# A change to a kernel

A Trainium2 kernel in Tile. Each change is traced through the code before it is run; then its result is given, and at the end why.

## The inputs

From the reference program:

~~~python
D_MODEL = 1024
BATCH = 1
SEQ = 512
DEPTH = 2
N_MIXERS = 2
N_A = (DEPTH + 1) // 2
N_B = DEPTH // 2
HG_HEAD_DIM = 128
HG_HEADS = D_MODEL // HG_HEAD_DIM
HG_DIM = HG_HEADS * HG_HEAD_DIM
HG_CHUNK = 64
D_INNER = 2 * D_MODEL
SSM_HEAD_DIM = 64
SSM_HEADS = D_INNER // SSM_HEAD_DIM
SSM_GROUPS = 8
SSM_HPG = SSM_HEADS // SSM_GROUPS
SSM_STATE = 128
SSM_CONV = 5
SSD_CHUNK = 128
GN = SSM_GROUPS * SSM_STATE
CONV_DIM = D_INNER + 2 * GN
B_PROJ = 2 * D_INNER + 2 * GN + 2 * SSM_HEADS
D_FF = ((8 * D_MODEL // 3 + 255) // 256) * 256
FFN_CONV = 3
EPS = 1e-6
kernel_name = "hgrn2_mamba2_convglu_bidir_hybrid"
_first_inputs = setup_inputs
_narrow_inputs = setup_inputs
~~~

The reference program's inputs, by name, type and shape:

~~~text
x: float32 [1, 512, 1024]
norm1_w: float32 [2, 1024]
norm2_w: float32 [2, 1024]
a_w_in: float32 [1, 1024, 5120]
a_lb_logits: float32 [3, 1024]
a_norm_w: float32 [1, 128]
a_w_out: float32 [1, 1024, 1024]
b_w_in: float32 [1, 1024, 6208]
b_conv_w: float32 [1, 5, 4096]
b_conv_b: float32 [1, 4096]
b_dt_bias: float32 [1, 2, 32]
b_a_log: float32 [1, 2, 32]
b_d_skip: float32 [1, 32]
b_norm_w: float32 [1, 2048]
b_w_out: float32 [1, 2048, 1024]
ffn_w_in: float32 [2, 1024, 5632]
ffn_conv_w: float32 [2, 3, 2816]
ffn_conv_b: float32 [2, 2816]
ffn_w_out: float32 [2, 2816, 1024]
final_norm_w: float32 [1024]
~~~

## The kernel

This version passes the check below. Parts that the changes do not touch are left out, as marked.

~~~python
from collections import deque
from contextlib import ExitStack
from itertools import chain
import concourse.bass as bass
import concourse.tile as tile
from concourse import mybir
from concourse._compat import with_exitstack
from concourse.masks import make_identity
F32 = mybir.dt.float32
F32R = mybir.dt.float32r
I32 = mybir.dt.int32
U8 = mybir.dt.uint8
AF = mybir.ActivationFunctionType
ALU = mybir.AluOpType
PSUM = bass.MemoryType.PSUM
DRAM = bass.MemoryType.DRAM
P = 128
Q = 32
T = 512
NB = T // P
D = 1024
ND = D // P
EPS = 1e-6
HGH = 8
DI = 2048
NG = 8
NH = 32
DFF = 2816
NFF = DFF // P
FHALF = (12, 10)
PAIRS = (66, 138, 214, 291)
LEVELS = (0, 5, 18, 32, 45)
ENDS = ((50, 55, 61, 67), (56, 61, 67, 74))
MAMBA = [(c[0], int(c[1:])) for c in "p0 z0 p1 z1 p2 z2 o1 p3 o1 z3 o2 p4 z4 o2 p5 z5 o2 p6 z6 p7 z7 o8".split()]
STEPS = (33, 44, 45, 53, 56, 60, 64, 70, 89)
LATE = {0: 21, 1: 1, 2: 4, 3: 4, 4: 2, 5: 3, 6: 3}
DTCOL = 64
SZ = 3
ARTANH = (0.11619523831039165, 0.1085165786592581, 0.14296291676788242, 0.19999850679099573, 0.33333333668798704)
def fl(t):
    return t.rearrange("p a b -> p (a b)")
def view(ap, offset, dims):
    return bass.AP(tensor=ap.tensor, offset=ap.offset + offset, ap=[ap.ap[0], *dims])
@with_exitstack
def tile_trunk(ctx: ExitStack, tc: tile.TileContext, x, norm1_w, norm2_w, a_w_in, a_lb_logits, a_norm_w, a_w_out,
               b_w_in, b_conv_w, b_conv_b, b_dt_bias, b_a_log, b_d_skip, b_norm_w, b_w_out,
               ffn_w_in, ffn_conv_w, ffn_conv_b, ffn_w_out, final_norm_w, out):
    nc = tc.nc
    V, A, G, PE = nc.vector, nc.scalar, nc.gpsimd, nc.tensor
    cst = ctx.enter_context(tc.tile_pool(name="cst", bufs=1))
    wp = ctx.enter_context(tc.tile_pool(name="wp", bufs=2))
    ps = ctx.enter_context(tc.tile_pool(name="ps", bufs=3, space=PSUM))
    dram = ctx.enter_context(tc.tile_pool(name="dram", bufs=1, space=DRAM))
    def proj_ps():
        return ps.tile([P, T], F32, tag="pp", name="pp", bufs=3)
    def misc_ps():
        return ps.tile([P, T], F32, tag="pm", name="pm", bufs=5)
    ident = cst.tile([P, P], F32, name="ident")
    make_identity(nc, ident)
    ones_r = cst.tile([P, P], F32R, name="ones")
    A.activation(ones_r, ident, AF.Copy, scale=0.0, bias=1.0)
    ones = ones_r.bitcast(F32)
    nhalf = cst.tile([P, NB], F32, name="nhalf")
    A.activation(nhalf, ones[:, 0:NB], AF.Copy, scale=-0.5)
    h = [cst.tile([P, T], F32, name=f"h{d}") for d in range(ND)]
    uhi = [cst.tile([P, T], F32R, name=f"uhi{d}") for d in range(ND)]
    ulo = [cst.tile([P, T], F32R, name=f"ulo{d}") for d in range(ND)]
    rbc = cst.tile([P, T], F32, name="rbc")
    ssum = cst.tile([P, T], F32, name="ssum")
    rtok = cst.tile([P, NB], F32, name="rtok")
    masks = {}
    colp = cst.tile([P, 4, P], F32, name="colp")
    coln = cst.tile([P, 16], F32, name="coln")
    dtbias = cst.tile([P, 1], F32, name="dtbias")
    nega = cst.tile([P, 1], F32, name="nega")
    lb = cst.tile([P, 8], F32, name="lb")
    olb = cst.tile([P, 8], F32, name="olb")
    W_N1 = (4, 0)
    def col(w, i):
        return (coln if w[0] == 4 else colp[:, w[0], :])[:, w[1] + i:w[1] + i + 1]
    def pv(p):
        return p.rearrange("p (a b) -> p a b", b=P)
    def bmask(m):
        return m.unsqueeze(1).to_broadcast([P, NB, m.shape[1]])
    plan, ready = deque(), deque()
    def want(key, parts, nk):
        for k0 in range(0, nk, 4):
            plan.append((key, [x[k0 * P:min(nk, k0 + 4) * P] for x in parts]))
    def want_out(key, w_out, k0, nk):
        for c in range(4):
            want((key, c), [w_out[k0 * P:(k0 + nk) * P, c * 256:(c + 1) * 256]], nk)
    def load(parts):
        nk = parts[0].shape[0] // P
        raw = wp.tile([P, 4, 256], F32, tag="raw", name="raw", bufs=3)
        c0 = 0
        for src in parts:
            n = src.shape[1]
            nc.sync.dma_start(raw[:, :nk, c0:c0 + n], src.rearrange("(k p) c -> p k c", p=P))
            c0 += n
        return raw, nk, c0
    def halves(raw, nk, c0):
        hi = wp.tile([P, 4, 256], F32R, tag="whi", name="whi", bufs=4)
        lo = wp.tile([P, 4, 256], F32R, tag="wlo", name="wlo", bufs=4)
        r = raw[:, :nk, :c0]
        A.copy(hi[:, :nk, :c0], r)
        V.tensor_tensor(lo[:, :nk, :c0], r, hi[:, :nk, :c0].bitcast(F32), ALU.subtract)
        return hi, lo
    def fetch(n):
        while plan and len(ready) < n:
            k, parts = plan.popleft()
            ready.append((k, halves(*load(parts))))
    def take(key, ahead=2):
        got = []
        while (ready or plan) and (ready[0][0] if ready else plan[0][0]) == key:
            if not ready:
                k, parts = plan.popleft()
                ready.append((k, halves(*load(parts))))
            got.append(ready.popleft()[1])
        assert got, key
        fetch(ahead)
        def part(i, k, c0, n=P):
            return got[k // 4][i][:, k % 4, c0:c0 + n]
        return part
    def mm3(dst, lhi, llo, rhi, rlo, start, stop):
        PE.matmul(dst, lhi, rhi, start=start, stop=False)
        PE.matmul(dst, lhi, rlo, start=False, stop=False)
        PE.matmul(dst, llo, rhi, start=False, stop=stop)
    def proj_ch(p, w, c0):
        yield from proj_chs([(p, w, c0)])
    def proj_chs(ps):
        for k in range(ND):
            for p, w, c0 in ps:
                mm3(p, w(0, k, c0), w(1, k, c0), uhi[k], ulo[k], k == 0, k == ND - 1)
            if k % 2:
                yield 2 * len(ps)
    def proj_tok(p, w, blks):
        for i, b in enumerate(blks):
            bs = slice(b * P, b * P + P)
            for k in range(ND):
                mm3(p[:, i * 256:(i + 1) * 256], uhi[k][:, bs], ulo[k][:, bs], w(0, k, 0, 256), w(1, k, 0, 256),
                    k == 0, k == ND - 1)
                if k % 4 == 3:
                    yield 2
    def weave(fill, jobs, t=0):
        todo = sorted(((t, i) for i, (_, times) in enumerate(jobs) for t in times), reverse=True)
        for c in fill:
            t += c
            while todo and todo[-1][0] <= t:
                next(jobs[todo.pop()[1]][0], None)
        while todo:
            next(jobs[todo.pop()[1]][0], None)
    def run(g):
        for _ in g:
            pass
    def prep(d, w, tmp):
        split(d, w, h[d])
        squares(d, tmp)
    def split(d, w, src):
        A.activation(uhi[d], src, AF.Copy, scale=col(w, d))
        V.scalar_tensor_tensor(ulo[d], src, col(w, d), uhi[d].bitcast(F32), ALU.mult, ALU.subtract)
    def squares(d, tmp):
        if d == 0:
            A.activation(ssum, h[d], AF.Square)
        else:
            sq = tmp.tile([P, T], F32, tag="pr", name="sq", bufs=2)
            A.activation(sq, h[d], AF.Square)
            V.tensor_tensor(ssum, ssum, sq, ALU.add)
    def sums():
        pst = misc_ps()
        for b in range(NB):
            for j in range(0, P, Q):
                PE.matmul(pst[j:j + Q, b:b + 1], ssum[:, b * P + j:b * P + j + Q], ones[:, 0:1], start=True, stop=True)
        return pst
    def stats(tmp):
        pst = sums()
        ms = tmp.tile([P, NB], F32, tag="ms", name="ms", bufs=2)
        V.tensor_scalar(ms, pst[:, 0:NB], 1.0 / D, EPS, ALU.mult, ALU.add)
        G.tensor_tensor(rtok, ms, nhalf, ALU.pow)
    def diagonals(tmp):
        hi, lo = (tmp.tile([P, T], F32R, tag="pr", name=n, bufs=2) for n in ("dhi", "dlo"))
        for b in range(NB):
            bs, r = slice(b * P, (b + 1) * P), rtok[:, b:b + 1]
            V.tensor_scalar(hi[:, bs], ident, r, None, ALU.mult)
            V.scalar_tensor_tensor(lo[:, bs], ident, r, hi[:, bs].bitcast(F32), ALU.mult, ALU.subtract)
        return hi, lo
    def spread(dg):
        pb = misc_ps()
        for n, d in enumerate(dg):
            PE.matmul(pb, ones_r, d, start=n == 0, stop=n == 1)
        A.copy(rbc, pb)
    def scales(tmp):
        stats(tmp)
        dg = diagonals(tmp)
        yield
        spread(dg)
        yield
    def out_proj(key, yhi, ylo, after):
        nk = len(yhi)
        for c in range(4):
            w = take((key, c))
            for i in range(2):
                d = 2 * c + i
                p = proj_ps()
                for k in range(nk):
                    mm3(p, w(0, k, i * P), w(1, k, i * P), yhi[k], ylo[k], k == 0, k == nk - 1)
                    if k % 2:
                        yield 2
# ... lines 208 to 216 left out
    def want_ffn(l):
        w_in, f = ffn_w_in[l], 0
        for n in FHALF:
            for f0 in range(f, f + n, 2):
                want((l, "g", f0), [w_in[:, f0 * P:f0 * P + 256]], ND)
                want((l, "v", f0), [w_in[:, DFF + f0 * P:DFF + f0 * P + 256]], ND)
            want_out((l, f), ffn_w_out[l], f, n)
            f += n
# ... lines 225 to 246 left out
    ip = xp_ctx.enter_context(tc.tile_pool(name="inp", bufs=1, reuse_waits="tile"))
    xt = ip.tile([P, 4, NB, 256], F32, name="xt")
    rows = ip.tile([P, 4, P], F32, name="rows")
    n1 = ip.tile([16, P], F32, name="n1")
    nc.scalar.dma_start(n1, norm1_w.rearrange("l (d p) -> (l d) p", p=P))
    def load_x(c):
        nc.sync.dma_start(xt[:, c], x[0, :, c * 256:(c + 1) * 256].rearrange("(b p) f -> p b f", p=P))
    def rowload(g, r, src):
        n = src.shape[0]
        nc.sync.dma_start(rows[r:r + n, g, :], src)
        return (g, r)
    parts = [plan.popleft()[1] for _ in range(4)]
    raws = [None] * 4
    raws[0] = load(parts[0])
    load_x(0)
    load_x(1)
    raws[2] = load(parts[2])
    load_x(2)
    load_x(3)
    raws[1] = load(parts[1])
    W_LB = rowload(0, 24, a_lb_logits.rearrange("l (d p) -> (l d) p", p=P))
    W_N2 = rowload(0, 0, norm2_w.rearrange("l (d p) -> (l d) p", p=P))
    W_FN = rowload(0, 16, final_norm_w.rearrange("(d p) -> d p", p=P))
    W_AN = rowload(0, 48, a_norm_w)
    W_BN = rowload(0, 49, b_norm_w.rearrange("l (d p) -> (l d) p", p=P))
    W_CB = rowload(0, 65, b_conv_b.rearrange("l (d p) -> (l d) p", p=P))
# ... lines 273 to 276 left out
    W_FW = [rowload(2, 32, fw[0]), rowload(3, 0, fw[1])]
    W_FB = rowload(3, 66, ffn_conv_b.rearrange("l (d p) -> (l d) p", p=P))
    for r in (0, 64):
        nc.sync.dma_start(dtbias[r:r + 64], b_dt_bias[0].rearrange("a (b c) -> (a b) c", c=1))
        nc.sync.dma_start(nega[r:r + 64], b_a_log[0].rearrange("a (b c) -> (a b) c", c=1))
    raws[3] = load(parts[3])
    def convcol(tap, i):
        return colp[:, 1 + tap // 4, (tap % 4) * 32 + i:(tap % 4) * 32 + i + 1]
    def first_masks():
        si = ip.tile([P, P], I32, name="si")
        ti = ip.tile([P, P], I32, name="ti")
        G.iota(si, pattern=[[0, P]], base=0, channel_multiplier=1)
        G.iota(ti, pattern=[[1, P]], base=0, channel_multiplier=0)
        xf = ip.tile([P, Q], F32, name="xf")
        ge = ip.tile([P, Q], F32, name="ge")
# ... lines 292 to 296 left out
        masks[0] = cst.tile([P, Q], U8, name="m0")
        V.tensor_scalar(masks[0], xf, 0.0, None, ALU.is_equal)
        for m in (2, 4, 8, 16):
            masks[m] = cst.tile([P, Q], U8, name=f"m{m}")
            V.tensor_scalar(ge, xf, float(m), None, ALU.is_ge)
            V.scalar_tensor_tensor(masks[m], xf, float(2 * m), ge, ALU.is_lt, ALU.mult)
    def params():
        for g, n in enumerate((97, 128, 98, 110)):
            pt = misc_ps()
            PE.transpose(pt[:, :n], rows[:n, g, :], ident[:n, :n])
            V.tensor_copy(colp[:, g, :n], pt[:, :n])
        l0, l1, l2 = (colp[:, 0, W_LB[1] + 8 * i:W_LB[1] + 8 * i + 8] for i in range(3))
        lmx = ip.tile([P, 8], F32, name="lmx")
        lex = ip.tile([P, 3, 8], F32, name="lex")
        lsm = ip.tile([P, 8], F32, name="lsm")
        V.tensor_tensor(lmx, l0, l1, ALU.max)
        V.tensor_tensor(lmx, lmx, l2, ALU.max)
        for i, l in enumerate((l0, l1, l2)):
            V.tensor_tensor(lex[:, i, :], l, lmx, ALU.subtract)
        yield
        A.activation(fl(lex), fl(lex), AF.Exp)
        A.activation(nega, nega, AF.Exp)
        V.tensor_scalar(nega, nega, -1.0, None, ALU.mult)
        V.tensor_tensor(lsm, lex[:, 0, :], lex[:, 1, :], ALU.add)
# ... lines 321 to 325 left out
    def come(*ds):
        for d in ds:
            px[d] = misc_ps()
            for b in range(NB):
                PE.transpose(px[d][:, b * P:(b + 1) * P], xt[:, d // 2, b, (d % 2) * P:(d % 2 + 1) * P], ident)
    def stay(*ds):
        for d in ds:
            V.tensor_copy(h[d], px[d])
    first = [proj_ps(), proj_ps(), proj_ps(), misc_ps()]
    def first_products(t, k0, nk, w):
        for k in range(k0, k0 + nk):
            for i in range(2):
                ws = slice(i * P, (i + 1) * P)
                mm3(first[2 * t + i], w[0][:, k % 4, ws], w[1][:, k % 4, ws], uhi[k], ulo[k], k == 0, k == ND - 1)
    mU = cst.tile([P, P], U8, name="mU")
    with tc.manual_schedule(engines={mybir.EngineType.PE, mybir.EngineType.DVE, mybir.EngineType.Activation}):
        pt = misc_ps()
        for _ in range(16):
            PE.transpose(pt[:, P:2 * P], ident, ident)
        PE.transpose(pt[:, :16], n1, ident[:16, :16])
        for _ in range(8):
            PE.transpose(pt[:, P:2 * P], ident, ident)
        first_masks()
        V.tensor_copy(coln, pt[:, :16])
        w = halves(*raws[0])
        come(0, 1)
# ... lines 352 to 374 left out
        sq = ip.tile([P, 4, 256], F32, name="sq")
        sqs = ip.tile([P, NB], F32, name="sqs")
# ... lines 377 to 381 left out
        ms = ip.tile([P, NB], F32, name="ms")
# ... lines 383 to 389 left out
        for i in range(2):
            for k in range(ND):
                mm3(first[4 + i], w(0, k, i * P), w(1, k, i * P), uhi[k], ulo[k], k == 0, k == ND - 1)
            if i == 0:
                spread(dg)
    xp_ctx.close()
    def hgrn2():
        st = ExitStack()
        pool = st.enter_context(tc.tile_pool(name="hg", bufs=1, reuse_waits="tile"))
        yhi = [pool.tile([P, T], F32R, name=f"yhi{i}") for i in range(HGH)]
        ylo = [pool.tile([P, T], F32R, name=f"ylo{i}") for i in range(HGH)]
        def t2k(tag, bufs, name=None):
            return pool.tile([P, T], F32, tag=tag, name=name or tag, bufs=bufs)
        heads = {}
        def proj_pair(j):
# ... lines 405 to 407 left out
            for i in range(2):
# ... lines 409 to 416 left out
                A.activation(s, t, AF.Sigmoid)
                q.append(t2k("q", 2))
                V.tensor_tensor(q[i], t, s, ALU.mult)
                F.append(pool.tile([P, 2, T], F32, tag="F", name="F", bufs=2))
            def gate(i, dr, w, p=None):
                if p is None:
                    p = proj_ps()
                    yield from proj_ch(p, w, i * P)
                t = t2k("pr", 2)
                V.tensor_tensor(t, p, rbc, ALU.mult)
                A.activation(t, t, AF.Sigmoid)
                hd = 2 * j + i
                V.tensor_scalar(F[i][:, dr, :], t, olb[:, hd:hd + 1], lb[:, hd:hd + 1], ALU.mult, ALU.add)
            wf = take(("a", j, 1)) if j > 0 else None
            for i in range(2):
# ... lines 432 to 436 left out
            v = pool.tile([P, NB, 256], F32, tag="v", name="v", bufs=2)
# ... lines 438 to 447 left out
            for i in range(2):
# ... lines 449 to 453 left out
                A.activation(s, t, AF.Sigmoid)
                g.append(t2k("g", 2))
                V.tensor_tensor(g[i], t, s, ALU.mult)
        def mix(hd):
            q, F, v, g = heads[hd]
            i = hd % 2
            KF, QB, QF, KB = range(4)
            kq = pool.tile([P, 4, T], F32, tag="kq", name="kq", bufs=2)
            A.activation(kq[:, KF, :], F[:, 0, :], AF.Copy, scale=-1.0, bias=1.0)
            A.activation(kq[:, KB, :], F[:, 1, :], AF.Copy, scale=-1.0, bias=1.0)
            V.tensor_tensor(kq[:, QF, :], q, F[:, 0, :], ALU.mult)
            V.tensor_tensor(kq[:, QB, :], q, F[:, 1, :], ALU.mult)
            at0 = t2k("at0", 2)
            atd = pool.tile([P, NB, Q], F32, tag="atd", name="atd", bufs=2)
            def strips(lhs, rhs, p):
                for b in range(NB):
                    for j in range(0, P, Q):
                        PE.matmul(p[j:j + Q, b * Q:(b + 1) * Q], lhs(b * P + j), rhs(b * P + j), start=True, stop=True)
            def pq(p):
                return p.rearrange("p (a b) -> p a b", b=Q)
            def keys(m):
                km = t2k("km", 4)
                A.copy(km.rearrange("p (a b c) -> p a b c", b=2, c=m),
                       view(kq, 0, [[2 * m, T // (2 * m)], [3 * T + m, 2], [1, m]]))
                return lambda o: km[:, o:o + Q]
            def queries(m):
                qm = t2k("qm", 2)
                A.copy(qm.rearrange("p (a b c) -> p a b c", b=2, c=m),
                       view(kq, T, [[2 * m, T // (2 * m)], [T + m, 2], [1, m]]))
                return lambda o: qm[:, o:o + Q]
            def widen(tot, m):
                n2, w = T // (2 * m), T // m
                def tv(half):
                    return view(tot, half, [[w, 2], [2, n2], [0, m]])
                qk2 = view(kq, QF * T + m, [[T, 2], [2 * m, n2], [1, m]])
                kq1 = view(kq, 0, [[T, 2], [2 * m, n2], [1, m]])
                V.tensor_tensor(qk2, qk2, tv(0), ALU.mult)
                V.tensor_tensor(kq1, kq1, tv(1), ALU.mult)
                nt = pool.tile([P, 2, n2], F32, tag=f"tot{m}", name=f"tot{m}", bufs=2 if m > 2 else 1)
                V.tensor_tensor(nt, view(tot, 0, [[w, 2], [2, n2]]), view(tot, 1, [[w, 2], [2, n2]]), ALU.mult)
                return nt
# ... lines 495 to 500 left out
            strips(km, lambda o: view(kq, T + o, [[2, Q // 2], [T + 1, 2], [1, 1]]), pl[:, P:2 * P])
            A.copy(atd, pq(pl[:, P:2 * P]))
            V.copy_predicated(atd, bmask(masks[0]), pq(pl[:, 0:P]))
            tot = widen(F, 1)
# ... lines 505 to 522 left out
            for b in range(NB):
                for j in range(0, P, Q):
                    t = b * P + (j ^ Q)
                    PE.matmul(pl[j:j + Q, t:t + Q], km(b * P + j), qm(t), start=True, stop=True)
            for b in range(NB):
                PE.matmul(pl[0:64, b * P + 64:b * P + 128], kq[:, KF, b * P:b * P + 64],
                          kq[:, QF, b * P + 64:b * P + 128], start=True, stop=True)
                PE.matmul(pl[64:128, b * P:b * P + 64], kq[:, KB, b * P + 64:b * P + 128],
                          kq[:, QB, b * P:b * P + 64], start=True, stop=True)
            for j in range(0, P, Q):
                t = j ^ Q
                A.copy(pv(at0[j:j + Q])[:, :, t:t + Q], pv(pl[j:j + Q])[:, :, t:t + Q])
            A.copy(pv(at0[0:64])[:, :, 64:128], pv(pl[0:64])[:, :, 64:128])
            A.copy(pv(at0[64:128])[:, :, 0:64], pv(pl[64:128])[:, :, 0:64])
            tot = widen(tot, 2 * Q)
            yield
            kt, blocks = [], ((0, 1, 2), (3, 2, 1))
            for a, bl in zip((KF, KB), blocks):
# ... lines 541 to 543 left out
                kt.append(pool.tile([P, 3 * P], F32, tag="kt", name="kt", bufs=2))
                A.copy(kt[-1], pl[:, 0:3 * P])
            yield
            states = {}
            for dr, bl in enumerate(blocks):
                pl = misc_ps()
                for n, b in enumerate(bl):
                    PE.matmul(pl[:, n * P:(n + 1) * P], kt[dr][:, n * P:(n + 1) * P], v[:, b, i * P:(i + 1) * P],
                              start=True, stop=True)
                sd = pool.tile([P, 3, P], F32, tag="sd", name="sd", bufs=2)
                A.copy(sd[:, 0, :], pl[:, 0:P])
                for n in (1, 2):
                    V.scalar_tensor_tensor(sd[:, n, :], sd[:, n - 1, :], tot[:, dr, bl[n]:bl[n] + 1],
                                           pl[:, n * P:(n + 1) * P], ALU.mult, ALU.add)
                for n, b in enumerate(bl):
                    states[dr, b + 1 - 2 * dr] = sd[:, n, :]
            yield
            po = misc_ps()
            for t in range(NB):
                ts = slice(t * P, (t + 1) * P)
                parts = [(at0[:, ts], v[:, t, i * P:(i + 1) * P])]
                parts += [(kq[:, a, ts], states[dr, t]) for dr, a in ((0, QF), (1, QB)) if (dr, t) in states]
                for n, (l, r) in enumerate(parts):
                    PE.matmul(po[:, ts], l, r, start=n == 0, stop=n == len(parts) - 1)
            on, sq = t2k("on", 1), kq[:, KF, :]
            ss = pool.tile([P, NB], F32, tag="ss", name="ss", bufs=2)
# ... lines 570 to 572 left out
            rs = pool.tile([P, NB], F32, tag="rs", name="rs", bufs=2)
# ... lines 574 to 576 left out
            yield
            pt = misc_ps()
            for t in range(NB):
                PE.transpose(pt[:, t * P:(t + 1) * P], on[:, t * P:(t + 1) * P], ident)
            y = on
            V.scalar_tensor_tensor(y, pt, col(W_AN, 0), g[i], ALU.mult, ALU.mult)
            A.copy(yhi[hd], y)
            V.tensor_tensor(ylo[hd], y, yhi[hd].bitcast(F32), ALU.subtract)
            yield
        def fill():
            for j in range(HGH // 2):
                yield from proj_pair(j)
            yield from out_proj("ao0", yhi[:6], ylo[:6], None)
        def both(a, b):
            for _ in LEVELS:
                next(a)
                next(b)
                yield
        jobs = []
        for j, t in enumerate(PAIRS):
            ab = [mix(2 * j + i) for i in range(2)]
            jobs.append((both(*ab), [t + f for f in LEVELS]))
            jobs += [(m, [t + f for f in e]) for m, e in zip(ab, ENDS)]
        with tc.manual_schedule(engines={mybir.EngineType.PE}):
# ... lines 601 to 603 left out
    def ffn(l, last):
        st = ExitStack()
        ypool = st.enter_context(tc.tile_pool(name="fy", bufs=1, reuse_waits="tile"))
        pool = st.enter_context(tc.tile_pool(name="ffn", bufs=1, reuse_waits="tile"))
        gp = [pool.tile([P, T + 2], F32, name=f"gp{i}") for i in range(2)]
# ... lines 609 to 611 left out
        def gate(f, p):
            g = gp[f % 2]
            V.tensor_tensor(g[:, 1:T + 1], p, rbc, ALU.mult)
            c = pool.tile([P, T], F32, tag="c", name="c", bufs=2)
            A.activation(c, g[:, 0:T], AF.Identity, scale=col(W_FW[l], f), bias=col(W_FB, l * NFF + f))
            for k in (1, 2):
                V.scalar_tensor_tensor(c, g[:, k:k + T], col(W_FW[l], k * NFF + f), c, ALU.mult, ALU.add)
            s = pool.tile([P, T], F32, tag="s", name="s", bufs=3)
            A.activation(s, c, AF.Silu)
            V.tensor_tensor(s, s, rbc, ALU.mult)
            return s
        def val(s, p):
            V.tensor_tensor(s, s, p, ALU.mult)
            yh = ypool.tile([P, T], F32R, tag="yh", name="yh", bufs=13)
            yl = ypool.tile([P, T], F32R, tag="yl", name="yl", bufs=13)
            A.copy(yh, s)
            V.tensor_tensor(yl, s, yh.bitcast(F32), ALU.subtract)
            return yh, yl
        def proj(w, i):
            p = proj_ps()
            run(proj_ch(p, w, i * P))
            return p
        f = 0
        for n, out_fn in zip(FHALF, (lambda key, yh, yl, pool: run(out_proj(key, yh, yl, None)), last)):
            ys = []
            f0 = f
            while f < f0 + n:
# ... lines 639 to 650 left out
                for i in range(2):
                    ys.append(val(gs[i], proj(wv, i) if pv[i] is None else pv[i]))
                f += 2
            out_fn((l, f0), [y[0] for y in ys], [y[1] for y in ys], pool)
        st.close()
    def mamba():
        st = ExitStack()
        ypool = st.enter_context(tc.tile_pool(name="my", bufs=1, reuse_waits="tile"))
        pool = st.enter_context(tc.tile_pool(name="mb", bufs=1, reuse_waits="tile"))
        NR = 2 * NH
        H = T // 2
        def t2k(tag, bufs):
            return pool.tile([P, T], F32, tag=tag, name=tag, bufs=bufs)
        col_t = pool.tile([P, NB, NR], F32, name="col_t")
        ec_t = pool.tile([P, NB, NR], F32, name="ec_t")
        dec_t = pool.tile([P, NB, NR], F32, name="dec_t")
        dt_t = pool.tile([P, NB, NR], F32, name="dt_t")
        al_b = pool.tile([P, NR, NB], F32, name="al_b")
        dsk = pool.tile([P, NH], F32, name="dsk")
        ac_d = dram.tile([NR, T], F32, name="ac_d")
        al_d = dram.tile([NR, NB], F32, name="al_d")
        nc.gpsimd.dma_start(dsk, b_d_skip.to_broadcast([P, NH]))
        xp = [pool.tile([P, T + 4], F32, name=f"xp{i}") for i in range(2)]
        for t in xp:
            V.memset(t[:, 0:2], 0.0)
            V.memset(t[:, T + 2:T + 4], 0.0)
        def conv(p, i, ch, tag, bufs):
            t = xp[i % 2]
            V.tensor_tensor(t[:, 2:T + 2], p, rbc, ALU.mult)
            c = t2k(tag, bufs)
            A.activation(c, t[:, 0:T], AF.Identity, scale=convcol(0, ch), bias=col(W_CB, ch))
            for k in range(1, 5):
                V.scalar_tensor_tensor(c, t[:, k:k + T], convcol(k, ch), c, ALU.mult, ALU.add)
            A.activation(c, c, AF.Silu)
            return c
        def r128(tag, bufs=2):
            return t2k(tag, bufs)[:, 0:H]
        def steps(x1):
            bias, na = dtbias, nega
            e, s, s2, acc = r128("sz", SZ), r128("th", 1), r128("pr"), r128("E1")
            V.tensor_scalar(x1, x1, bias, None, ALU.add)
            A.activation(e, x1, AF.Abs)
            A.activation(e, e, AF.Exp, scale=-1.0)
            V.tensor_scalar(s, e, 2.0, None, ALU.add)
            V.reciprocal(s, s)
# ... lines 696 to 703 left out
            V.scalar_tensor_tensor(dt, s, 2.0, x1, ALU.mult, ALU.add)
            la, cu = r128("R", 4), r128("R", 4)
            V.tensor_scalar(la, dt, na, None, ALU.mult)
            V.tensor_scalar(e, dt, 1e-38, None, ALU.max)
            A.activation(e, e, AF.Ln)
            al = pool.tile([P, 2], F32, name="al")
            for r0 in range(0, P, NR):
                fw, bw = slice(r0, r0 + NH), slice(r0 + NH, r0 + NR)
                for b in range(2):
                    bs = slice(b * P, (b + 1) * P)
                    V.tensor_tensor_scan(cu[fw, bs], ones[fw], la[fw, bs], 0.0, ALU.mult, ALU.add)
                    rev = [[-1, P]]
                    V.tensor_tensor_scan(view(cu[bw], b * P + P - 1, rev), ones[bw], view(la[bw], b * P + P - 1, rev),
                                         0.0, ALU.mult, ALU.add)
                V.tensor_copy(al[fw], view(cu[fw], P - 1, [[P, 2]]))
                V.tensor_copy(al[bw], view(cu[bw], 0, [[P, 2]]))
            for i in range(2):
                nc.sync.dma_start(ac_d[:, i * H:(i + 1) * H], cu[i * NR:(i + 1) * NR])
                nc.sync.dma_start(al_d[:, 2 * i:2 * i + 2], al[i * NR:(i + 1) * NR])
            nc.sync.dma_start(al_b, al_d.rearrange("(o a) b -> o a b", o=1).to_broadcast([P, NR, NB]))
            V.tensor_tensor(e, e, cu, ALU.subtract)
            yield
            for src, dst, fn in ((cu, ec_t, AF.Exp), (e, col_t, AF.Copy), (dt, dt_t, AF.Copy)):
                pt = misc_ps()
                for b in range(2):
                    PE.transpose(pt[:, b * P:(b + 1) * P], src[:, b * P:(b + 1) * P], ident)
                A.activation(dst.rearrange("p (i b) r -> p b i r", b=2),
                             pt[:, 0:T // 2].rearrange("p (b i r) -> p b i r", b=2, r=NR), fn)
            V.tensor_tensor(dec_t, col_t, al_b.rearrange("p r b -> p b r"), ALU.add)
            A.activation(fl(dec_t), fl(dec_t), AF.Exp)
            A.activation(fl(al_b), fl(al_b), AF.Exp)
        groups = {}
        def proj_group(g):
            wbc = take(("bc", g))
            r = []
            pbc, bc = [], ((16 + g, "sb", 1), (24 + g, "sc", 2))
            for i in range(2):
                pbc.append(proj_ps())
                if g == 0 and i == 0:
                    pd = proj_ps()
                    wd = take("dt")
                    yield from proj_chs([(pbc[0], wbc, 0), (pd, wd, 0)])
                else:
                    yield from proj_ch(pbc[i], wbc, i * P)
                if g > 0:
                    r.append(conv(pbc[i], i, *bc[i]))
            if g == 0:
                r.append(conv(pbc[0], 0, *bc[0]))
                x1 = r128("cb", 1)
                for n in range(2):
                    rs = slice(n * NR, (n + 1) * NR)
                    hs = slice(n * H, (n + 1) * H)
                    V.tensor_tensor(x1[rs], pd[rs, hs], rbc[rs, hs], ALU.mult)
                r.append(conv(pbc[1], 1, *bc[1]))
            wx = take(("x", g))
            for i in range(2):
                p = proj_ps()
                yield from proj_ch(p, wx, i * P)
                r.append(conv(p, i, 2 * g + i, "sx", 2))
                if g == 0 and i == 0:
                    step0 = steps(x1)
                    next(step0)
                    groups["steps"] = step0
            z = []
            groups[g] = (*r, z)
        def proj_z(g):
            z = groups[g][4]
            wz = take(("z", g))
            for c in range(2):
                p = proj_ps()
                yield from proj_tok(p, wz, (2 * c, 2 * c + 1))
                z.append(t2k("sz", SZ))
                for b in range(2):
                    bs = slice(b * 256, (b + 1) * 256)
                    A.activation(z[c][:, bs], p[:, bs], AF.Silu, scale=rtok[:, 2 * c + b:2 * c + b + 1])
        def h4(ap):
            return ap.rearrange("p n (h e) -> p n h e", e=64)
        def mix(g):
            sb, sc, sx0, sx1, z = groups[g]
            hs = 4 * g
            b_t = pool.tile([P, NB, P], F32, tag="bt", name="bt", bufs=1)
            pt = misc_ps()
            for b in range(NB):
                PE.transpose(pt[:, b * P:(b + 1) * P], sb[:, b * P:(b + 1) * P], ident)
            A.copy(fl(b_t), pt)
            pcb = misc_ps()
            for b in range(NB):
                bs = slice(b * P, (b + 1) * P)
                PE.matmul(pcb[:, bs], sb[:, bs], sc[:, bs], start=True, stop=True)
            cb = t2k("cb", 1)
            A.copy(cb, pcb)
            yield
            x_t = pool.tile([P, NB, 256], F32, tag="xt", name="xt", bufs=1)
            for c in range(2):
                pt = misc_ps()
                for b in range(2):
                    for i, sx in enumerate((sx0, sx1)):
                        o = b * 256 + i * P
                        tb = 2 * c + b
                        PE.transpose(pt[:, o:o + P], sx[:, tb * P:(tb + 1) * P], ident)
                A.copy(fl(x_t[:, 2 * c:2 * c + 2, :]), pt)
            yield
            def hv(t, c0, n, dr):
                return t[:, c0:c0 + n, dr * NH + hs:dr * NH + hs + 4].unsqueeze(3).to_broadcast([P, n, 4, 64])
            def weights(j):
                hd = hs + j
                e2 = []
                for dr in range(2):
                    r = t2k("R", 4)
                    nc.sync.dma_start(r, ac_d[dr * NH + hd:dr * NH + hd + 1, :].to_broadcast([P, T]))
                    e = t2k(f"E{dr}", (5, 2)[dr])
                    for b in range(NB):
                        bs = slice(b * P, (b + 1) * P)
                        A.activation(e[:, bs], r[:, bs], AF.Identity, bias=col_t[:, b, dr * NH + hd:dr * NH + hd + 1])
                    e2.append(e)
                V.copy_predicated(pv(e2[1]), bmask(mU), pv(e2[0]))
                A.activation(e2[1], e2[1], AF.Exp)
                V.tensor_tensor(e2[0], e2[1], cb, ALU.mult)
                return e2[0]
            ws = []
            xds = []
            for dr in range(2):
                xd = pool.tile([P, 3, 256], F32, tag="xd", name="xd", bufs=2)
                V.tensor_tensor(h4(xd), h4(x_t[:, dr:dr + 3, :]), hv(dec_t, dr, 3, dr), ALU.mult)
                xds.append(xd)
            hin = []
            for dr in range(2):
                yield
                hi = pool.tile([P, 3, 256], F32, tag=f"hin{dr}", name="hin", bufs=1)
                pa, pb = misc_ps(), misc_ps()
                order = (0, 1, 2) if dr == 0 else (2, 1, 0)
                dsts = (pa[:, 0:256], pa[:, 256:512], pb[:, 0:256])
                for dst, c in zip(dsts, order):
                    PE.matmul(dst, b_t[:, dr + c, :], xds[dr][:, c, :], start=True, stop=True)
                for n, c in enumerate(order):
                    dst = dsts[n]
                    if n == 0:
                        A.copy(hi[:, c, :], dst)
                    else:
                        prev = order[n - 1]
                        r0 = dr * NH + hs
                        e = al_b[:, r0:r0 + 4, dr + c].unsqueeze(2).to_broadcast([P, 4, 64])
                        V.tensor_tensor(hi[:, c, :].rearrange("p (h e) -> p h e", e=64),
                                        hi[:, prev, :].rearrange("p (h e) -> p h e", e=64), e, ALU.mult)
                        V.tensor_tensor(hi[:, c, :], hi[:, c, :], dst, ALU.add)
                hin.append(hi)
                ws.append(weights(dr))
            cd = pool.tile([P, NB], F32, tag="cd", name="cd", bufs=2)
            th = t2k("th", 1)
            for b in range(NB):
                bs = slice(b * P, (b + 1) * P)
                V.scalar_tensor_tensor(th[:, bs], cb[:, bs], 1.0, ident, ALU.mult, ALU.mult, accum_out=cd[:, b:b + 1])
            dx = pool.tile([P, NB, 4], F32, tag="dx", name="dx", bufs=2)
            V.tensor_tensor(dx, dt_t[:, :, NH + hs:NH + hs + 4], cd.unsqueeze(2).to_broadcast([P, NB, 4]), ALU.mult)
            V.tensor_tensor(dx, dx, dsk[:, hs:hs + 4].unsqueeze(1).to_broadcast([P, NB, 4]), ALU.add)
            y = pool.tile([P, NB, 256], F32, tag="y", name="y", bufs=1)
            V.tensor_tensor(h4(y), h4(x_t), dx.unsqueeze(3).to_broadcast([P, NB, 4, 64]), ALU.mult)
            ws += [weights(j) for j in (2, 3)]
            for dr in range(2):
                yield
                for c0 in (0, 2):
                    cs = [c for c in range(c0, c0 + 2) if (c > 0 if dr == 0 else c < NB - 1)]
                    po = misc_ps()
                    for i, c in enumerate(cs):
                        PE.matmul(po[:, i * 256:(i + 1) * 256], sc[:, c * P:(c + 1) * P],
                                  hin[dr][:, c - 1 if dr == 0 else c, :], start=True, stop=True)
                    k = len(cs)
                    t = t2k("pr", 2)
                    tv = t.rearrange("p (n f) -> p n f", f=256)[:, 0:k, :]
                    V.tensor_tensor(h4(tv), h4(po.rearrange("p (n f) -> p n f", f=256)[:, 0:k, :]),
                                    hv(ec_t, cs[0], k, dr), ALU.mult)
                    V.tensor_tensor(y[:, cs[0]:cs[0] + k, :], y[:, cs[0]:cs[0] + k, :], tv, ALU.add)
            yield
            py = [misc_ps(), misc_ps()]
            for b in range(NB):
                for j in range(4):
                    o = (b % 2) * 256 + j * 64
                    for i in (0, 64):
                        PE.matmul(py[b // 2][i:i + 64, o:o + 64], ws[j][:, b * P + i:b * P + i + 64],
                                  x_t[:, b, j * 64:(j + 1) * 64], start=True, stop=True)
            ss = pool.tile([P, NB], F32, tag="ss", name="ss", bufs=2)
            for c in range(2):
                yv = fl(y[:, 2 * c:2 * c + 2, :])
                V.tensor_tensor(yv, yv, py[c], ALU.add)
                V.tensor_tensor(yv, yv, z[c], ALU.mult)
                for b in range(2):
                    bs = slice(b * 256, (b + 1) * 256)
                    A.activation(z[c][:, bs], yv[:, bs], AF.Square, accum_out=ss[:, 2 * c + b:2 * c + b + 1])
            V.tensor_scalar(ss, ss, 1.0 / 256, EPS, ALU.mult, ALU.add)
            rs = pool.tile([P, NB], F32, tag="rs", name="rs", bufs=2)
            G.tensor_tensor(rs, ss, nhalf, ALU.pow)
            for b in range(NB):
                A.activation(y[:, b, :], y[:, b, :], AF.Copy, scale=rs[:, b:b + 1])
            yield
            yhi, ylo = [], []
            for i in range(2):
                yhi.append(ypool.tile([P, T], F32R, tag="yh", name="yh", bufs=6))
                ylo.append(ypool.tile([P, T], F32R, tag="yl", name="yl", bufs=6))
                pt = misc_ps()
                for b in range(NB):
                    PE.transpose(pt[:, b * P:(b + 1) * P], y[:, b, i * P:(i + 1) * P], ident)
                n = col(W_BN, 2 * g + i)
                A.activation(yhi[i], pt, AF.Copy, scale=n)
                V.scalar_tensor_tensor(ylo[i], pt, n, yhi[i].bitcast(F32), ALU.mult, ALU.subtract)
            ys[g] = (yhi, ylo)
            yield
        ys = {}
        def out_part(g0, g1, after):
            return out_proj(("bo", g0), [y for g in range(g0, g1) for y in ys[g][0]],
                            [y for g in range(g0, g1) for y in ys[g][1]], after)
        def outs():
            for k in (0, 2, 4):
                yield from out_part(k, k + 2, None)
            yield from out_part(6, 7, None)
# ... lines 918 to 932 left out
        def out_units(n):
            return 8 * min(n, 12) + 4 * max(n - 12, 0)
        out_at = [0]
        def step_columns():
            run(groups["steps"])
            yield
        jobs, t, nout = [(scales(pool), [12, 18]), (step_columns(), [DTCOL])], 0, 0
        for kind, g in MAMBA:
            if kind == "p":
                if g == 0:
                    t += 8
                jobs.append((mix(g), [t + LATE.get(g, 0) + o for o in STEPS]))
                t += 32
            elif kind == "z":
# ... lines 947 to 954 left out
    def last_out(key, yhi, ylo, pool):
        o = [pool.tile([P, D], F32, tag="o", name="o", bufs=NB) for _ in range(NB)]
        wl = pool.tile([P, 256], F32, name="wl")
        nc.gpsimd.dma_start(wl, final_norm_w[D - 256:D].rearrange("(a c) -> a c", a=1).to_broadcast([P, 256]))
        nk, po, last = len(yhi), [None], 6
        ms1, ms, sqt = (pool.tile([P, NB], F32, name=n) for n in ("ms1", "msl", "sqt"))
        def finish(d, p):
# ... lines 962 to 969 left out
            if d == 3:
                for b in range(NB):
                    A.copy(o[b][:, 0:512], to[b])
            if d == last - 1:
                for b in range(NB):
                    A.copy(o[b][:, 512:768], to[b // 2][:, b % 2 * 256:b % 2 * 256 + 256])
                pst = sums()
                V.tensor_scalar(ms1, pst[:, 0:NB], 1.0 / D, EPS, ALU.mult, ALU.add)
        def close(b, p):
            r, bs, hi = rtok[:, b:b + 1], slice(b, b + 1), o[b][:, 768:D]
            V.tensor_tensor(hi, hi, p[:, 0:256], ALU.add)
            sq = pool.tile([P, 256], F32, tag="sql", name="sql", bufs=2)
            A.activation(sq, hi, AF.Square, accum_out=sqt[:, bs])
            V.scalar_tensor_tensor(ms[:, bs], sqt[:, bs], 1.0 / D, ms1[:, bs], ALU.mult, ALU.add)
            G.tensor_tensor(r, ms[:, bs], nhalf[:, bs], ALU.pow)
            V.tensor_scalar(o[b][:, 0:512], o[b][:, 0:512], r, None, ALU.mult)
            A.activation(o[b][:, 512:768], o[b][:, 512:768], AF.Copy, scale=r)
            V.scalar_tensor_tensor(hi, hi, r, wl, ALU.mult, ALU.mult)
            for ds in (slice(0, 512), slice(512, D)):
                nc.sync.dma_start(out[0, b * P:(b + 1) * P, ds], o[b][:, ds])
        left = iter(())
        with tc.manual_schedule(engines={mybir.EngineType.PE}):
            for b0 in (0, 2):
                pt = misc_ps()
                for b in (b0, b0 + 1):
                    for i in range(2):
                        t = (b - b0) * 256 + i * P
                        PE.transpose(pt[:, t:t + P], h[last + i][:, b * P:(b + 1) * P], ident)
                for b in (b0, b0 + 1):
                    A.copy(o[b][:, 768:D], pt[:, (b - b0) * 256:(b - b0) * 256 + 256])
            for c in range(3):
                w = take((key, c))
                if c != 1:
                    po = [[misc_ps() for _ in range(NB if c == 0 else 2)]]
                for i in range(2):
                    p = proj_ps()
                    for k in range(nk):
                        mm3(p, w(0, k, i * P), w(1, k, i * P), yhi[k], ylo[k], k == 0, k == nk - 1)
                        if k == nk // 2:
                            run(left)
# ... lines 1010 to 1012 left out
            for b in range(NB):
                bs = slice(b * P, (b + 1) * P)
                p = proj_ps()
                for k in range(nk):
                    mm3(p[:, 0:256], yhi[k][:, bs], ylo[k][:, bs], w(0, k, 0, 256), w(1, k, 0, 256), k == 0, k == nk - 1)
                    if k == nk // 2:
                        run(left)
# ... lines 1020 to 1024 left out
_INS = ['x', 'norm1_w', 'norm2_w', 'a_w_in', 'a_lb_logits', 'a_norm_w', 'a_w_out', 'b_w_in', 'b_conv_w', 'b_conv_b',
        'b_dt_bias', 'b_a_log', 'b_d_skip', 'b_norm_w', 'b_w_out', 'ffn_w_in', 'ffn_conv_w', 'ffn_conv_b',
        'ffn_w_out', 'final_norm_w']
_OUTS = [((1, 512, 1024), 'float32')]
def kernel(**inputs):
# ... lines 1030 to 1036 left out
    for name in _INS:
        a = _np.ascontiguousarray(inputs[name])
        arrays[f"in_{name}_dram"] = a
        args.append(nc.dram_tensor(f"in_{name}_dram", a.shape, _mybir.dt.from_np(a.dtype), kind="ExternalInput").ap())
    for i, (shape, dtype) in enumerate(_OUTS):
        dt = _mybir.dt.from_np(_np.dtype(dtype))
        args.append(nc.dram_tensor(f"out_{i}_dram", shape, dt, kind="ExternalOutput").ap())
# ... lines 1044 to 1049 left out
~~~

## The check

Each version is built for the chip and then run in the instruction-level simulator with its race detector on. The run must end, and the outputs must be finite and agree with the reference within bounds. A version can fail by a data race, a semaphore race, a deadlock, NaN or inf, wrong values, a read of memory that it has not written, or a refusal by the build. The simulator fills memory that was never written with NaN and refuses most reads of bytes that still belong to an earlier tile. Tile gives a tile its slot at its first write; tiles of one tag take their slots in the order in which the code first writes them, while other ready work may be reordered; a deadlock over slots is found when the kernel is built.

## Change 1, to the kernel above

~~~diff
--- before.py
+++ after.py
@@ -814,10 +814,9 @@
                     e = t2k(f"E{dr}", (5, 2)[dr])
                     for b in range(NB):
                         bs = slice(b * P, (b + 1) * P)
-                        A.activation(e[:, bs], r[:, bs], AF.Identity, bias=col_t[:, b, dr * NH + hd:dr * NH + hd + 1])
+                        A.activation(e[:, bs], r[:, bs], AF.Exp, bias=col_t[:, b, dr * NH + hd:dr * NH + hd + 1])
                     e2.append(e)
                 V.copy_predicated(pv(e2[1]), bmask(mU), pv(e2[0]))
-                A.activation(e2[1], e2[1], AF.Exp)
                 V.tensor_tensor(e2[0], e2[1], cb, ALU.mult)
                 return e2[0]
             ws = []
~~~

### Trace

1. The only hunk is in `weights(j)` inside mamba's `mix(g)`. The four block activations per direction change from `AF.Identity` to `AF.Exp`, still reading `r[:, bs]` and bias `col_t[:, b, ...]` and writing `e[:, bs]`. The later `A.activation(e2[1], e2[1], AF.Exp)` is removed. Buffers touched: tags R (4), E0 (5), E1 (2), the mask `mU` and `cb`. No PSUM bank, shape, index or explicit semaphore changes.

2. Operand legality. `e` and `r` are [P, 512] F32 SBUF tiles and the bias is a [P,1] SBUF column. The Trainium skill's ScalarE page, "Activation LUTs", gives ACTIVATE as func(scale*in+bias) with a per-partition bias. Exp is already used here on `dec_t`. The build has no new reason to refuse.

3. Slots. For one g, `weights` runs for j = 0, 1, then 2, 3. Each call writes R, E0, R, E1 first, exactly as before. The E0 tiles (4 live in `ws`, 5 slots) are read by the `py` matmuls, and E1 is released after the multiply. The removed instruction was a second write of E1, not a first write, so slot order is unchanged and no wait cycle is added.

4. Ordering. Before: four ScalarE writes of `e2[1]`, predicated copy on VectorE, Exp on ScalarE, multiply on VectorE. After: four ScalarE writes, predicated copy, multiply. The copy followed by the multiply is now a same-engine read-after-write on VectorE. The VectorE page warns that DRAIN does not make this safe without a semaphore. Both accesses go through tile `e2[1]`, and the code is not in a critical section, so Tile's tracked dependency supplies the wait. The manual schedule lists PE. This question closes.

5. Do the selected values agree? Before: exp(select(a0, a1)). After: select(exp(a0), exp(a1)). `V.copy_predicated(pv(e2[1]), bmask(mU), pv(e2[0]))` moves elements without arithmetic, so every chosen element is the same Exp of the same sum. Then `V.tensor_tensor(e2[0], e2[1], cb, ALU.mult)` overwrites all of `e2[0]`, so rejected elements do not reach `ws`. A finite mismatch has no source.

6. What do the rejected elements hold? In `steps`, `la = dt * nega` with `nega = -exp(a_log)`, so la is not positive. The forward scan gives cu[t] = la[0] + ... + la[t] per 128-token block. `e` becomes ln(dt) - cu, which is transposed into `col_t`. At partition s and column t the exponent is therefore cu[t] - cu[s] + ln dt[s]. For t >= s the difference is at most 0. For t < s it is the positive sum of |la| over t+1..s.

7. Numbers for one forward block. At s=0, t=0 the difference is 0. At s=64, t=0 it is 64 steps of |la|. At s=127, t=0 it is 127 steps. fp32 Exp overflows near 88.7, so with ln dt near -2 a mean |la| above about 0.71 suffices. With a decay rate of 16, that is a mean dt of only 0.045. The backward direction mirrors this: s=0, t=127 also sums 127 steps.

8. Was this guarded before? Identity stored the large exponents as finite numbers, selection discarded them, and Exp then saw only nonpositive decay differences plus ln dt. Of the other exponentials, `ec_t` (exp of cu) and `dec_t` (ln dt - cu + block total) also use decay differences that are not positive. The changed line is the only one that exponentiates the growing side.

9. Does the input reach that size? The values of `b_dt_bias`, `b_a_log` and the dt projection come from `setup_inputs`, which is not printed. Part of `steps` is left out too. The chunk of 128 and the guard `V.tensor_scalar(e, dt, 1e-38, None, ALU.max)` suit a wide range of dt, and 32 heads with two directions give many columns, of which one needs to overflow.

10. Consequence of overflow. The infinity is first written to `e[:, bs]` and may be read by the predicated copy. Step 5 shows it is absent from the final output when only the rejected side overflows, so failure depends on intermediate values being held finite.

11. Weighing. Slots, ordering, legality and selected values hold. The remaining fault is positive exponents entering Exp before the triangular selection, with infinity in `e2[0]` or `e2[1]` on the way. It depends on unseen decay sizes, but 127 accumulated steps make it likely. The forecast is a non-finite intermediate at the first `weights` call with a fast-decaying head; a pass remains possible if decays are mild or discarded infinities are tolerated.

Verdict before the run: it produces NaN or inf (chance of passing: 36 in 100).

### Result

The version produced NaN or inf.

~~~text
NonfiniteError: dt.float32@R_7449_set:[[512, 128], [1, 128]]_acted has 1240 nonfinite elements, 7.568359375%
~~~

## Trying a fix

Steps 6 to 8 and 10 found this. In the message, `R_7449` viewed as [[512, 128], [1, 128]] matches `r[:, bs]`; Exp of it overflowed in 1240 of 16384 elements, 7.568359375%. The exponent needs a ceiling before the fused activation, since the later selection is too late.

~~~diff
--- before.py
+++ after.py
@@ -665,4 +665,5 @@
         ec_t = pool.tile([P, NB, NR], F32, name="ec_t")
         dec_t = pool.tile([P, NB, NR], F32, name="dec_t")
+        cap_t = pool.tile([P, NB, NR], F32, name="cap_t")
         dt_t = pool.tile([P, NB, NR], F32, name="dt_t")
         al_b = pool.tile([P, NR, NB], F32, name="al_b")
@@ -730,4 +731,5 @@
                 A.activation(dst.rearrange("p (i b) r -> p b i r", b=2),
                              pt[:, 0:T // 2].rearrange("p (b i r) -> p b i r", b=2, r=NR), fn)
+            V.tensor_scalar(cap_t, col_t, -1.0, 80.0, ALU.mult, ALU.add)
             V.tensor_tensor(dec_t, col_t, al_b.rearrange("p r b -> p b r"), ALU.add)
             A.activation(fl(dec_t), fl(dec_t), AF.Exp)
@@ -815,4 +817,5 @@
                     for b in range(NB):
                         bs = slice(b * P, (b + 1) * P)
+                        V.tensor_scalar(r[:, bs], r[:, bs], cap_t[:, b, dr * NH + hd:dr * NH + hd + 1], None, ALU.min)
                         A.activation(e[:, bs], r[:, bs], AF.Exp, bias=col_t[:, b, dr * NH + hd:dr * NH + hd + 1])
                     e2.append(e)
~~~

With `r` at most 80 - col, the fused exponent stays near or below 80, under the fp32 limit of about 88.7. Selected exponents are at most about ln dt, so the minimum leaves them alone. `cap_t` adds 1 KiB per partition; the printed pools appear to leave a few KiB, though left-out tiles may use some. Slot order of R, E0 and E1 is unchanged, and Tile orders the in-place minimum between the DMA and the activation. Chance of passing: 88 in 100.

The patched version passed the check.

The pass confirms that capping `r` before the fused Exp removes the overflow, and that `cap_t` fits with the left-out tiles, which the forecast left open. It does not show how close the exponents come to 80, and the patched version was not run on a chip. The patch cures the fault and keeps the fused Exp and its bias. It gives up 1 KiB per partition and adds one VectorE minimum per block, eight per `weights` call, and one VectorE instruction in `steps` that fills `cap_t`.

## Why change 1 failed

The rule comes from the message: a ScalarE activation's result (`_acted`) holding infinity or NaN stops the run, even if a later instruction would discard it. Before the change, `AF.Identity` kept the large exponents finite, and Exp ran only after `V.copy_predicated` had dropped them.

By the code a chip would likely be unharmed: the predicated copy does no arithmetic, and rejected infinities never reach `ws`. `mU` is filled in lines left out. Not run.

The trace in hindsight. The forecast was right, by the real cause. Steps 6 to 8 decided it. Recounted: 64 and 127 steps hold, (88.7 + 2)/127 is 0.714, and 0.714/16 is 0.045. The backward corner s=0, t=127 also sums 127 steps.

Step 4's "The manual schedule lists PE" rests on a left-out line for mamba; the printed ones that list PE alone stand in hgrn2 and last_out, and a third, at the start, also lists DVE and Activation. Step 9 guessed at the size of the decays, since `setup_inputs` is not printed. The failing result settles that doubt, and also step 10's, whether a discarded intermediate counts: it does. The patched version agrees: bounding the exponent alone, with the selection still after Exp, was enough. Step 11's "first `weights` call with a fast-decaying head" is not confirmed by the message.

To carry over. When an exponential is moved ahead of a selection, work out the exponent's largest value on the rejected side (here the sign and largest sum of the decay differences), because the simulator rejects an infinity there even if the result discards it.
